# A change to a kernel

A Trainium2 kernel in raw Bass. Each change is traced through the code before it is run; then its result is given, and at the end why.

## The inputs

From the reference program:

~~~python
D_MODEL = 1024
BATCH = 1
SEQ = 512
DEPTH = 1
MIX_WIDTH = D_MODEL
NSA_WIDTH = MIX_WIDTH // 2
NSA_HEAD_DIM = 64
NSA_HEADS = NSA_WIDTH // NSA_HEAD_DIM
NSA_KV_HEADS = 2
NSA_GROUP = NSA_HEADS // NSA_KV_HEADS
NSA_KV_WIDTH = NSA_KV_HEADS * NSA_HEAD_DIM
CMP_STRIDE = 16
CMP_BLOCK = 2 * CMP_STRIDE
CMP_HIDDEN = 4 * NSA_HEAD_DIM
SEL_BLOCK = 64
N_SELECT = 16
WINDOW = 512
Q_BLOCK = 128
FORCED_SCORE = 1.0e4
MLSTM_WIDTH = MIX_WIDTH - NSA_WIDTH
MLSTM_HEADS = 4
MLSTM_V_DIM = MLSTM_WIDTH // MLSTM_HEADS
MLSTM_QK_DIM = MLSTM_V_DIM // 2
MLSTM_QK_WIDTH = MLSTM_HEADS * MLSTM_QK_DIM
MLSTM_CHUNK = 64
CONV_WIDTH = 4
REL_BUCKETS = 32
REL_MAX_DISTANCE = 128
MEM_TOKENS = 256
XATTN_HEADS = 4
XATTN_HEAD_DIM = D_MODEL // XATTN_HEADS
D_FF = -(-8 * D_MODEL // (3 * 256)) * 256
NORM_EPS = 1e-6
NEG_INF = -1.0e30
IN_WIDTH = sum(IN_SIZES)
IN_OFFSETS = tuple(int(o) for o in np.cumsum(IN_SIZES)[:-1])
DEPTH_2 = 2
N_A = DEPTH_2 // 2
N_B = DEPTH_2 - N_A
N_HEADS = 16
def setup_inputs(seed=0):
    out = dict(first_inputs(seed))
    for name, value in second_inputs(seed + 1).items():
        if name != "x":
            out[name + "_2"] = value
    return out
def setup_inputs(seed=0):
    import zlib
    import numpy as np
    out = dict(_drawn_inputs(seed))
    spreads = {}
    factors = {'cmp_pos_k': 8.0,
     'cmp_pos_v': 6.615,
     'conv_b': 5.522,
     'mlstm_norm': 3.57,
     'mix_norm_post': 3.404,
     'xattn_norm_pre': 4.263,
     'mem_norm': 2.747,
     'xattn_norm_post': 4.194,
     'ffn_norm_pre': 3.757,
     'ffn_norm_post': 5.925,
     'ffn1_norm_2': 8.0,
     'mix_norm_2': 8.0,
     'ffn2_norm_2': 8.0,
     'conv_b_pw1_2': 59.51,
     'conv_b_dw_2': 53.205,
     'conv_ln_g_2': 45.592,
     'conv_ln_b_2': 64.0,
     'conv_b_pw2_2': 61.584,
     'kv_norm_2': 26.468,
     'final_norm_2': 8.698}
    for name, (base, spread) in spreads.items():
        noise = np.random.default_rng([zlib.crc32(name.encode()), seed]).standard_normal(out[name].shape)
        drawn = base * np.exp(spread * noise) if base else spread * noise
        out[name] = __import__('jax').numpy.asarray(drawn.astype(out[name].dtype))
    for name, factor in factors.items():
        out[name] = (out[name] * factor).astype(out[name].dtype)
    return out
~~~

## The kernel

This version passes the check below. Parts that the changes do not touch are left out, as marked.

~~~python
import concourse.bass as bass
import numpy as np
from concourse import mybir
from contextlib import ExitStack
P = 128
D, S, MEM, DFF = 1024, 512, 256, 2816
HALF = 256
KC = D // P
FC = DFF // P
TB = S // P
DH = 64
NCMP = S // 16 - 1
GW = 2 * NCMP + 2
TAPS = 31
PAD = TAPS - 1
# ... lines 16 to 22 stand in the diff
UNIT = KC * P
RING = 4
DN_KS = [(0, 8), (8, 8), (16, 6)]
GT, MI, MF = 0, 32, 64
HBM_BIAS = P + S
STAGES = [("in", 24, 24), ("cmp", 8, 0), ("out", 8, 8), ("xkv", 16, 16), ("xq", 8, 8), ("xo", 8, 8),
# ... lines 29 to 31 left out
OPERANDS = [("mix", 8), ("cmp", 2), ("nsa", 4), ("ml", 4), ("mem", 8), ("xq", 8), ("xo", 8),
# ... lines 33 to 48 left out
    found, at = {}, 0
# ... lines 50 to 54 left out
UEND = {n: U0[n] + k for n, k, _ in STAGES}
BEND = {n: B0[n] + b for n, _, b in STAGES}
R0, _ = starts(OPERANDS)
# ... lines 58 to 60 left out
NORM, _ = starts([(n, stats) for n, _, _, stats in NORMS])
# ... lines 62 to 69 left out
class Steps:
    def __init__(self, eng, sem):
        self.eng, self.sem, self.base, self.n = eng, sem, 0, 0
    def done(self, instruction):
        self.eng.wait_ge(self.sem, self.mark(instruction))
# ... lines 75 to 85 left out
def block_program(nc, t, out):
    f32, f32r = mybir.dt.float32, mybir.dt.float32r
    ALU, ACT, AX = mybir.AluOpType, mybir.ActivationFunctionType, mybir.AxisListType
    mult, add, sub, amax, amin = ALU.mult, ALU.add, ALU.subtract, ALU.max, ALU.min
    ctx = ExitStack()
    with ctx:
        def held(stack):
            return lambda name, width, dt=f32: stack.enter_context(nc.sbuf_tensor(name, [P, width], dt))
        sb = held(ctx)
        def sem(name):
            return ctx.enter_context(nc.semaphore(name))
        def dram(name, shape):
            return nc.dram_tensor(name, shape, f32).ap()
# ... lines 99 to 101 left out
        rB = sb("rB", S)
        sq, acc = sb("sq", 2 * S), sb("acc", S)
        t0, t1 = sb("t0", S), sb("t1", S)
# ... lines 105 to 110 stand in the diff
            sq_x = held(ph)("sq_x", 2 * S)
        with ExitStack() as ph:
            p = held(ph)
            qT, kS, kW = p("qT", 4 * S), p("kS", S), p("kW", S)
            v_nsa = p("v_nsa", TB * 2 * P)
# ... lines 116 to 121 stand in the diff
                toep = p2("toep", 8 * S)
                with ExitStack() as r:
                    p3 = held(r)
# ... lines 125 to 127 left out
                onehot, r_bias = qk[:, 0:S + 8], mo[:, 0:HBM_BIAS]
                with ExitStack() as r:
                    p3 = held(r)
                    n_p, pT, pT_cmp = p3("n_p", 4 * 2 * S), p3("pT", 2 * 2 * S), p3("pT_cmp", 2 * S)
# ... lines 132 to 140 stand in the diff
            m_hi, m_lo = p("m_hi", KC * MEM, f32r), p("m_lo", KC * MEM, f32r)
            kx, vx, qx = p("kx", KC * MEM), p("vx", 2 * D), p("qx", KC * S)
            px, pxT = p("px", 3 * MEM), p("pxT", 2 * 2 * S)
        with ExitStack() as ph:
            p = held(ph)
            o_hi, o_lo = p("o_hi", KC * S, f32r), p("o_lo", KC * S, f32r)
            with ExitStack() as q:
                p2 = held(q)
                u_conv, cv = p2("u_conv", KC * (S + PAD)), p2("cv", KC * S)
                diag_w, c_acc = p2("diag_w", 2 * TAPS_PE * P), p2("c_acc", 2 * S)
                c_product, ln_s = p2("c_product", 4 * S), p2("ln_s", S)
            with ExitStack() as q:
                p2 = held(q)
                qkv, v_st = p2("qkv", 2 * 3 * S), p2("v_st", 2 * S)
                s_w, s_keep = p2("s_w", 3 * 2 * S), p2("s_keep", 2 * 2 * S)
                s_rest, s_wT = p2("s_rest", 2 * 2 * R_ROW), p2("s_wT", 2 * 2 * S)
                ident_b, mask_b = held(q)("ident_b", P, mybir.dt.bfloat16), held(q)("mask_b", P, mybir.dt.bfloat16)
# ... lines 158 to 163 stand in the diff
        evacuated = sem("evacuated")
        op_hi, op_lo = sem("op_hi"), sem("op_lo")
        f_hi, f_lo = sem("f_hi"), sem("f_lo")
        squared, summed = sem("squared"), sem("summed")
        stat_done, root_done, r_done = sem("stat_done"), sem("root_done"), sem("r_done")
        vec_in, cst_in, mem_in = sem("vec_in"), sem("cst_in"), sem("mem_in")
        x_in = [sem(f"x_in{i}") for i in range(4)]
        posted = sem("posted")
        y_half, yb_late = sem("y_half"), sem("yb_late")
        x_squared, x_summed = sem("x_squared"), sem("x_summed")
        acted, inner_made, acted_mix, m_out = (sem(n) for n in ("acted", "inner_made", "acted_mix", "ml_out"))
        dve_step, act_step, pe_step = sem("dve_step"), sem("act_step"), sem("pe_step")
        spilled, fetched = ([sem(f"{n}{i}") for i in range(2)] for n in ("spilled", "fetched"))
        rel_in, bias_psum, bias_sb, bias_out, toep_in = (sem(n) for n in ("rel_in", "bias_psum", "bias_sb", "bias_out", "toep_in"))
        v_ready, v_turned, v_stored = sem("v_ready"), sem("v_turned"), sem("v_stored")
        conv_in, gates_in, gates_turned, gates_out = (sem(n) for n in ("conv_in", "gates_in", "gates_turned", "gates_out"))
# ... lines 180 to 187 stand in the diff
            sem("c_" + n) for n in ("glu", "diag", "pe", "taps", "product_made", "product_used", "conv", "cent", "norm", "acc_made",
                                    "sq", "sums"))
        ln_first, ln_s_made, ln_parts, ln_var_made = sem("ln_first"), sem("ln_s_made"), sem("ln_parts"), sem("ln_var_made")
        ln_r_made, ln_spread = sem("ln_r_made"), sem("ln_spread")
        s_v, s_vout, s_qk, s_kept, s_taken, s_scan, s_wt, s_turned, s_wT_made, s_pv, s_const = (
            sem("st_" + n) for n in ("v", "vout", "qk", "kept", "taken", "scan", "wt", "turned", "wT_made", "pv", "const"))
        last_out, out_done, w2_in = sem("last_out"), sem("out_done"), sem("w2_in")
        gb_in, bias_fill, pad_done, gather_part, gates_part, m_abs = (sem(n) for n in ("gb_in", "bias_fill", "pad_done", "gather_part", "gates_part", "ml_abs"))
# ... lines 196 to 206 left out
        def stick_pair(tile, slot, n, row=S, at=0):
            return tile[:, slot * 2 * row:(slot + 1) * 2 * row].rearrange("p (h n) -> p h n", n=row)[:, :, at:at + n]
        def cut(tile, k, w=S):
            return tile[:, bass.ds(k * w, w)]
        def col(name, c=0):
            return vec[:, bass.ds(c + VEC[name], 1)]
        def const(name, rows=P, lo=0, hi=None):
            size = dict(CONSTS)[name]
# ... lines 215 to 220 stand in the diff
            return u_conv[:, c * (S + PAD) + k:c * (S + PAD) + k + S]
        ln_delta, ln_square_of, ln_r = small[:, 40:44], small[:, 44:48], small[:, 48:52]
# ... lines 223 to 229 left out
        def tokens(half, n=HALF):
# ... lines 231 to 241 left out
        def _(sp):
# ... lines 243 to 261 left out
            def stage_down(name, w):
                w = flat(w)
                q0 = U0[name] // RING
                for it in rounds(sp, KC // 4):
                    for j in range(12):
                        k0, kn = DN_KS[j % 3]
                        src = w[bass.ds(4 * it + j // 3, 1), :, k0 * P:(k0 + kn) * P].rearrange("u p n -> (u p) n")
# ... lines 269 to 311 left out
        def _(pe):
# ... lines 313 to 334 left out
                nc.tensor.matmul(bank[7][:, 0:n], const("ones"), acc[:, 0:n], start=True, stop=True).then_inc(stat_done, 1)
# ... lines 336 to 355 left out
                    last = nc.tensor.matmul(bank[b][:, 0:HALF], const("ones"), sq_x[:, half * S + i * HALF:half * S + (i + 1) * HALF],
                                            start=i == 0, stop=i == 1)
# ... lines 358 to 360 left out
                nc.tensor.matmul(bank[b][:, 0:HALF], const("ones"), acc[:, tokens(half)], start=True, stop=True).then_inc(stat_done, 1)
# ... lines 362 to 373 left out
            def dense_after_post(name, hi, lo, operand, post, late):
# ... lines 375 to 377 left out
                for half in range(2):
                    for k in range(KC):
                        pe.wait_ge(op_lo, R0[operand] + KC * half + k + 1)
                        for j in range(4):
# ... lines 382 to 385 left out
                            for m, (w, o) in enumerate(((w_hi, hi), (w_lo, hi), (w_hi, lo))):
                                last = nc.tensor.matmul(bank[j][:, tokens(half)], w[:, at:at + P], half_of(o, k, half),
                                                        start=half == 0 and k == 0 and m == 0, stop=k == KC - 1 and m == 2,
                                                        skip_group_check=True)
# ... lines 390 to 441 left out
            for b in range(22):
# ... lines 443 to 446 left out
                if b - 1 in V_IN:
# ... lines 448 to 452 left out
                    src = (t0, t1)[idx % 2]
# ... lines 454 to 472 left out
            for w in range(2):
                pe.wait_ge(op_lo, R0["cmp"] + w + 1)
                for uu in range(4):
# ... lines 476 to 484 left out
                    last.then_inc(w_used, 1)
# ... lines 486 to 489 left out
            for h in range(2):
                for f in range(2):
                    nc.tensor.matmul(bank[4][h * DH:(h + 1) * DH, 0:NCMP], w2(0, f), hid(0, f, h), start=f == 0, stop=f == 1)
            pe.wait_ge(hid_act, 4)
            pe.wait_ge(gates_out, 1)
            for h in range(2):
                for c in range(4):
                    for f in range(2):
                        at = (2 + f) * GW + h * NCMP
# ... lines 499 to 504 stand in the diff
                for qb in range(TB):
                    for c in range(4):
                        for half in range(2):
                            rs = slice(half * DH, (half + 1) * DH)
                            at = qb * P + c * 32
                            last = nc.tensor.matmul(bank[2 + half][:, at:at + NCMP], qT[rs, c * S + qb * P:c * S + (qb + 1) * P],
# ... lines 511 to 519 left out
            def nsa_scores(s):
                c, qb, br = NSA_ITEMS[s]
                for half in range(2):
                    if s >= 2:
                        pe.wait_ge(n_add, 2 * (s - 2) + half + 1)
                    elif s == 1:
                        pe.wait_ge(k_add, 1 + half)
                    rs = slice(half * DH, (half + 1) * DH)
                    nc.tensor.matmul(bank[2 * (s % 2) + half][:, 0:nsa_n(s)], qT[rs, c * S + qb * P:c * S + (qb + 1) * P],
                                     (kS, kW)[br - 1][rs, 0:nsa_n(s)], start=True, stop=True).then_inc(n_qk, 1)
            def nsa_turn(s):
                qb = NSA_ITEMS[s][1]
                pe.wait_ge(n_pT, s + 1)
                for half in range(2):
                    pe.wait_ge(n_scaled, 2 * s + half + 1)
                    for k in range(qb + 1):
                        last = nc.tensor.transpose(bank[4 + half][:, k * P:(k + 1) * P], nsa_p(s, half, S)[:, k * P:(k + 1) * P], ident)
                last.then_inc(n_turned, 1)
            def nsa_values(s):
# ... lines 539 to 544 stand in the diff
                    for half in range(2):
                        at = k * 2 * P + (br - 1) * P + half * DH
                        src = (s % 2) * 2 * S + half * S + k * P
                        last = nc.tensor.matmul(bank[6 + c % 2][half * DH:(half + 1) * DH, qb * P:(qb + 1) * P], v_nsa[:, at:at + DH],
                                                pT[:, src:src + P], start=first and k == 0, stop=False, skip_group_check=True)
                if done:
                    pe.wait_ge(cmp_out, 2)
                    for half in range(2):
                        at = (half * 4 + c) * DH
# ... lines 554 to 559 stand in the diff
                    nsa_scores(s)
                if s == 1:
                    cmp_turn()
                if 0 <= s - 2 < NI:
# ... lines 564 to 610 stand in the diff
                    last = columns_by_half(bank[j], w[:, at:at + P], o, k * S, S, k == 0 and m == 0,
                                           k == KC - 1 and m == 2)
                return last
            for j in range(4):
                bank_free(B0["out"] + j)
# ... lines 616 to 626 stand in the diff
                    last = out_parts(j, k)
                    if k == KC - 1:
                        last.then_inc(w_used, 1)
# ... lines 630 to 705 left out
                    last = nc.tensor.matmul(bank[7][:], const("ones"), cut(cv, c), start=c == 0, stop=c == 1)
# ... lines 707 to 713 left out
                    last = nc.tensor.matmul(bank[7][:, b:b + 1], cv[:, c * S + b * P:c * S + (b + 1) * P], const("one"),
                                            start=i == 0 and b == 0, stop=i == KC - 1, skip_group_check=True)
# ... lines 716 to 720 left out
                    last = nc.tensor.matmul(bank[6][:, b:b + 1], sq[:, at:at + P], const("one"), start=i == 0 and b == 0,
                                            stop=i == KC - 1, skip_group_check=True)
# ... lines 723 to 833 left out
        def _(act):
            steps = Steps(act, act_step)
# ... lines 836 to 849 left out
            def root(name, dst=rB, n=S, eps="norm_eps"):
# ... lines 851 to 882 left out
            def post_tile(norm, src, dst, gain, c, half=None):
# ... lines 884 to 886 left out
                nc.scalar.activation(dst[:, c * S + at:c * S + at + n], src[:, 0:n], ACT.Copy,
                                     scale=col(gain, c)).then_inc(yb_late if half else evacuated, 1)
            def half_root(name, half, b):
                act.wait_ge(stat_done, NORM[name] + half + 1)
                nc.scalar.activation(rB[:, tokens(half)], bank[b][:, 0:HALF], ACT.Sqrt, scale=1.0 / D,
                                     bias=const("norm_eps")).then_inc(root_done, 1)
            def operand_pair(post, base, gain, half, p):
# ... lines 894 to 898 left out
                dst = cut(sq_x, half) if p == 0 else cut(sq, 1)
# ... lines 900 to 924 left out
            def hidden(w):
                for f in range(2):
                    act.wait_ge(hid_bias, 2 * w + f + 1)
                    at = (2 * w + f) * GW
                    nc.scalar.activation(cmp_h[:, at:at + 2 * NCMP], cmp_h[:, at:at + 2 * NCMP], ACT.Silu,
                                         bias=cmp_h[:, at + 2 * NCMP:at + 2 * NCMP + 1]).then_inc(hid_act, 1)
            for u in range(8):
                split("cmp", 0, 4, u + 2)
                if u == 3:
                    act.wait_ge(m_abs, 2)
                    steps.done(nc.scalar.activation(ml_rows[4], ml_rows[4], ACT.Exp, scale=-1.0))
                    nc.scalar.activation(ml_rows[4], ml_rows[4], ACT.Ln, bias=const("one", 4)).then_inc(m_soft, 1)
                if u == 5:
                    hidden(0)
# ... lines 939 to 944 stand in the diff
            for s in range(NI + 5):
                if s < NI:
                    for half in range(2):
                        act.wait_ge(n_add, 2 * s + half + 1)
                        p = nsa_p(s, half, nsa_n(s))
                        nc.scalar.activation(p, p, ACT.Exp, scale=-1.0, bias=nsa_col(0, s, half),
                                             accum_out=nsa_col(1, s, half)).then_inc(n_exp, 1)
                if s == 1:
                    act.wait_ge(n_turned, 1)
                    nc.scalar.activation(pT_cmp[:], banks[1][:, 0:2 * S], ACT.Copy).then_inc(n_pT, 1)
                r = s - 2
                if 0 <= r < NI:
                    act.wait_ge(n_turned, r + 2)
                    if r >= 2:
                        act.wait_ge(n_pv, r - 1)
# ... lines 960 to 993 stand in the diff
            for u in range(8):
                if u >= 2:
                    split("out", 0, 4, u + 2)
                if u == 0:
                    root("mem", rM, MEM)
# ... lines 999 to 1087 left out
            def products(c, i0, i1):
                p = SHARES[c][0]
                for i in range(i0, i1):
# ... lines 1091 to 1095 left out
                    nc.scalar.activation(cut(c_product, n % 4), conv_tap(c, p + i), ACT.Identity, scale=col("w_dw", c * TAPS + p + i),
                                         bias=col("b_dw", c) if i == 0 else const("zero")).then_inc(c_product_made, 1)
# ... lines 1098 to 1228 left out
        def _(dve):
# ... lines 1230 to 1359 left out
            for b in range(22):
# ... lines 1361 to 1363 left out
                src = bank[b % 4][:]
# ... lines 1365 to 1428 left out
            def hidden_bias(w):
                for f in range(2):
                    dst = cut(cmp_h, 2 * w + f, GW)
                    steps.done(V.tensor_copy(dst, bank[2 * w + f][:, GW:2 * GW]))
                    V.tensor_tensor(dst, bank[2 * w + f][:, 0:GW], dst, add).then_inc(hid_bias, 1)
            row = lambda k: ml_rows[k]
# ... lines 1435 to 1443 left out
            def gate_rows_2():
# ... lines 1445 to 1452 left out
                V.tensor_scalar(row(2), row(2), -1.0, None, mult).then_inc(m_row, 1)
            for u in range(8):
# ... lines 1455 to 1460 left out
                if u == 3 or u == 7:
                    dve.wait_ge(w_used, U0["cmp"] + u + 1)
                    hidden_bias(u // 4)
            V.tensor_reduce(of_group[:], ident.rearrange("p (c j) -> p c j", j=32), AX.X, add).then_inc(k_group, 1)
            dve.wait_ge(cmp_proj, 1)
            V.tensor_copy(kc[:, 0:NCMP], bank[4][:, 0:NCMP]).then_inc(cmp_out, 1)
            dve.wait_ge(k_group, 1)
            values = bank[5][:, 0:P].rearrange("p (h d) -> p h d", d=DH)
# ... lines 1469 to 1474 stand in the diff
            NI = len(NSA_ITEMS)
            def nsa_lo(c):
                dve.wait_ge(op_hi, R0["nsa"] + c + 1)
                V.tensor_tensor(cut(h_lo, c), bank[6 + c % 2][:], cut(h_hi, c).bitcast(f32), sub).then_inc(op_lo, 1)
            def nsa_add(s):
                c, qb, br = NSA_ITEMS[s]
                n = nsa_n(s)
                for half in range(2):
# ... lines 1483 to 1486 left out
                    V.tensor_tensor_reduce(nsa_p(s, half, n), bank[2 * (s % 2) + half][:, 0:n], toep[:, h * S:h * S + n][:, ::-1], -1.0, 3.0e38,
                                           add, amin, nsa_col(0, s, half)).then_inc(n_add, 1)
# ... lines 1489 to 1500 left out
            def cmp_add():
                dve.wait_ge(k_qk, 1)
                dve.wait_ge(k_clear, 1)
                for half in range(2):
                    scores = bank[2 + half][:].rearrange("p (q c j) -> p q c j", c=4, j=32)
                    bias = toep[:].rearrange("p (h j) -> p h j", j=S)[:, 4 * half:4 * half + 4]
                    dst = cmp_p[:, half * S:(half + 1) * S].rearrange("p (q c j) -> p q c j", c=4, j=32)
# ... lines 1508 to 1515 left out
            def cmp_scale():
# ... lines 1517 to 1525 left out
                V.tensor_tensor(blocks, blocks, per_block(factor_of), mult).then_inc(k_exp, 1)
            V.memset(cmp_p, NEG).then_inc(k_clear, 1)
            cmp_add()
            for s in range(NI + 6):
                if s < NI:
# ... lines 1531 to 1533 left out
                if 0 <= s - 1 < NI:
                    nsa_scale(s - 1)
# ... lines 1536 to 1577 stand in the diff
            for u in range(8):
                if u >= 2:
                    split("out", 0, 4, u + 2)
                if u == 1:
                    factor("mem", rM, MEM).then_inc(r_done, 1)
                dve.wait_ge(w_used, U0["out"] + u + 1)
# ... lines 1584 to 1587 left out
            for u in range(8):
# ... lines 1589 to 1591 left out
                dve.wait_ge(w_used, U0["xkv"] + u + 1)
# ... lines 1593 to 1650 left out
            def taps(c, n0, n1):
                p, q, _ = SHARES[c]
                own = c >= KC - 2
                dst = bank[c - (KC - 2)] if own else bank[4 + c % 2]
                for n in range(n0, n1):
# ... lines 1656 to 1663 left out
                    if n == 0 and own:
                        done = V.tensor_scalar(dst[:], conv_tap(c, k), w, None, mult)
                    else:
                        done = V.scalar_tensor_tensor(dst[:], conv_tap(c, k), w, dst[:], mult, add)
# ... lines 1668 to 1734 left out
            def spill(n0, per_round, by=None):
                def after(it, j):
# ... lines 1737 to 1739 left out
                    to = (t0, t1)[j % 2][:]
# ... lines 1741 to 1780 left out
        def _(pool):
            G = nc.gpsimd
# ... lines 1783 to 1785 left out
            def sum_chunks(name, n=S):
# ... lines 1787 to 1790 left out
                for c in range(KC):
                    pool.wait_ge(squared, SQ0[name] + c + 1)
                    pool.wait_ge(summed, base + c + 1)
                    G.tensor_tensor(acc[:, 0:n], acc[:, 0:n], sq[:, (c % 2) * S:(c % 2) * S + n], add).then_inc(summed, 1)
            def sum_post(name):
                pool.wait_ge(stat_done, NORM[name])
                G.memset(acc[:], 0.0).then_inc(summed, 1)
                i = 0
                for half in (None, 0, 1):
                    for c in range(WHOLE[name]) if half is None else range(WHOLE[name], KC):
# ... lines 1801 to 1803 left out
                        G.tensor_tensor(acc[:, cols], acc[:, cols], sq[:, 0:cols.stop - cols.start], add).then_inc(summed, 1)
# ... lines 1805 to 1807 left out
            pool.wait_ge(bias_fill, 1)
            pool.dma_start(bias_dram, r_bias[0:8, :]).then_inc(bias_out, 16)
# ... lines 1810 to 1816 stand in the diff
            sum_chunks("xq")
            sum_post("post_x")
            sum_post("post_ffn")
            sum_chunks("pw1")
            for c in range(KC):
                acc_c = cut(c_acc, c % 2)
                for i in range(1, SHARES[c][1]):
# ... lines 1824 to 1829 left out
                    G.tensor_tensor(acc_c, cut(c_product, (n - 1) % 4) if i == 1 else acc_c, cut(c_product, n % 4),
                                    add).then_inc(c_product_used, 2 if i == 1 else 1)
# ... lines 1832 to 1865 left out
def constants():
    r = np.arange(P)
    one = np.ones((P, P), np.float32)
# ... lines 1869 to 1879 left out
def lay_out(a):
# ... lines 1881 to 1891 left out
    nq, kc, vc, ks, vs, kw, vw, gt, mq, mk, mv, mi, mf, mo = parts
# ... lines 1893 to 1899 left out
    half = lambda m: np.split(m, 2, axis=1)
# ... lines 1901 to 1932 left out
~~~

## The check

Each version is built for the chip and then run in the instruction-level simulator with its race detector on. The run must end, and the outputs must be finite and agree with the reference within bounds. A version can fail by a data race, a semaphore race, a deadlock, NaN or inf, wrong values, a read of memory that it has not written, or a refusal by the build. The simulator fills memory that was never written with NaN and refuses most reads of bytes that still belong to an earlier tile. The race detector takes semaphore waits and drains, with what follows from them, as order. Queue order serves between TensorE's matmuls and transposes, except in the row-tile case below; on another engine it does not order a compute instruction's write after an earlier compute instruction's read, whatever the distance. It also counts as data races, when nothing orders them, two engines on one PSUM bank and 32-partition quadrant, reads included; two matmuls from different row tiles of one tiling mode into one bank and quadrant; and two Pool instructions in which different Q7 cores both read or both write the same 16 partitions, the cores being counted from each operand's start partition. A wait on an engine's compute instruction covers its earlier compute instructions. Most reads of SBUF or PSUM bytes last written under another tensor's name are refused, padding included.

## Change 1, to the kernel above

~~~diff
--- before.py
+++ after.py
@@ -16,7 +16,10 @@
 SHARES = [(7, 11, 13)] * (KC - 2) + [(12, 7, 12)] * 2
 TAPS_PE = max(p for p, _, _ in SHARES)
 NSA_ITEMS = [(c, qb, br) for c in range(4) for qb in range(TB) for br in (1, 2)]
-FACTOR_BANK = [5, 6, 7, 4]
+ML_ITEMS = [(pair, kb) for pair in range(2) for kb in range(TB)]
+ML_AT = [0, S, 2 * S - P, 2 * S + P]
+ML_ROW = 2 * S + 2 * P
+ML_COLUMN_BANK, FACTOR_BANK = [4, 5], [5, 4, 6, 7]
 NEG = -1.0e30
 STICK_ITEMS = [(p, qb) for p in range(KC) for qb in range(TB)]
 R_ROW = S + 8
@@ -105,6 +108,8 @@
         small = sb("small", 64)
         with ExitStack() as h:
             yb_h = held(h)("yb_h", KC * S)
+        with ExitStack() as h:
+            ml_space = held(h)("ml_space", 2 * KC * S)
         h_hi, h_lo = sb("h_hi", KC * S, f32r), sb("h_lo", KC * S, f32r)
         with ExitStack() as ph:
             a_hi, a_lo = held(ph)("a_hi", FC * S, f32r), held(ph)("a_lo", FC * S, f32r)
@@ -116,6 +121,7 @@
             v_ml = p("v_ml", TB * 4 * P)
             qk, mo, gsb = p("qk", 4 * S), p("mo", 4 * S), p("gsb", S)
             gate, kc = p("gate", TB * 24), p("k_cmp", NCMP + 1)
+            ml_col = p("ml_col", 2 * 4 * TB)
             cmp_h, cmp_w2, gbias = p("cmp_h", 4 * GW), p("cmp_w2", 4 * DH), p("gbias", 2)
             with ExitStack() as q:
                 p2 = held(q)
@@ -132,9 +138,9 @@
                     v_cmp, cmp_cols, of_group = p3("v_cmp", 2 * 4 * DH), p3("cmp_cols", 3 * 32), p3("of_group", 4)
             with ExitStack() as q:
                 p2 = held(q)
-                rows = p2("rows", 5 * S)
-                a_col, decay, weight = p2("a_col", TB * 4), p2("decay", 2 * S), p2("weight", 2 * S)
-                diag, floor, h_ml = p2("diag", 2 * P), p2("floor", S), p2("h_ml", 4 * S)
+                decay, weight_sum = p2("decay", 4 * ML_ROW), p2("weight_sum", 4 * S)
+                h_ml, sq_ml = p2("h_ml", 4 * S), p2("sq_ml", 2 * S)
+                floor_2, ml_f, tiny = p2("floor_2", 4 * TB), p2("ml_f", 4 * TB), p2("tiny", 1)
         with ExitStack() as ph:
             p = held(ph)
             yb_x, mem, rM = p("yb_x", KC * S), p("mem", KC * MEM), p("rM", MEM)
@@ -158,6 +164,7 @@
         banks = [ctx.enter_context(nc.psum_tensor(f"bank{i}", [P, 4 * S], f32)) for i in range(2)]
         bank = [banks[i // 4][:, (i % 4) * S:(i % 4 + 1) * S] for i in range(8)]
         bias_dram, qkv_dram = dram("bias_by_distance", (8, HBM_BIAS)), dram("stick_qkv", (KC, P, 3, S))
+        stab_dram = dram("ml_stabilizer", (4, S))
         raw_in = [sem(f"raw_in{i}") for i in range(RING)]
         w_hi_made, w_lo_made = sem("w_hi_made"), sem("w_lo_made")
         w_used = sem("w_used")
@@ -180,8 +187,9 @@
         gathered, hid_done, hid_bias, hid_act, cmp_proj, cmp_out = (sem(n) for n in ("gathered", "hid_done", "hid_bias", "hid_act", "cmp_proj", "cmp_out"))
         n_qk, n_add, n_exp, n_scaled, n_turned, n_pT, n_pv = (sem("nsa_" + n) for n in ("qk", "add", "exp", "scaled", "turned", "pT", "pv"))
         k_qk, k_clear, k_add, k_exp, k_group = (sem("cmp_" + n) for n in ("qk", "clear", "add", "exp", "group"))
-        m_row, m_col, m_colout, m_bc, m_floor, m_qk, m_diag, m_decay, m_weight, m_pv, m_h, m_sq, m_sum, m_root = (
-            sem("ml_" + n) for n in ("row", "col", "colout", "bc", "floor", "qk", "diag", "decay", "weight", "pv", "h", "sq", "sum", "root"))
+        m_row, m_col, m_colout, m_stab_out, m_stab_in, m_masked, m_floor, m_qk, m_decay, m_weight, m_added, m_pv = (
+            sem("ml_" + n) for n in ("row", "col", "colout", "stab_out", "stab_in", "masked", "floor", "qk", "decay", "weight", "added", "pv"))
+        m_h, m_sq, m_den, m_ms, m_var, m_root = (sem("ml_" + n) for n in ("h", "sq", "den", "ms", "var", "root"))
         m_soft, m_inv, m_factor = sem("ml_soft"), sem("ml_inv"), sem("ml_factor")
         x_qk, x_max, x_exp, x_scaled, x_turned, x_pT, x_pv = (sem("x_" + n) for n in ("qk", "max", "exp", "scaled", "turned", "pT", "pv"))
         c_glu, c_diag, c_pe, c_taps, c_product_made, c_product_used, c_conv, c_cent, c_norm, c_acc_made, c_sq, c_sums = (
@@ -215,6 +223,19 @@
             return cst[0:rows, CST[name] + lo:CST[name] + (size if hi is None else hi)]
         ident = const("ident")
         ml_rows = [sq[0:4, 0:S], rB[0:4, :], sq[0:4, S:2 * S], acc[0:4, :], t0[0:4, :], t1[0:4, :]]
+        stab, stab_masked = ml_space[:, 12 * S:16 * S], ml_space[:, 4 * S:8 * S]
+        def ml_decay(i, half):
+            pair, kb = ML_ITEMS[i]
+            at = (2 * pair + half) * ML_ROW + ML_AT[kb]
+            return decay[:, at:at + S - kb * P]
+        def ml_both(i):
+            pair, kb = ML_ITEMS[i]
+            both_rows = decay[:, 2 * pair * ML_ROW:(2 * pair + 2) * ML_ROW].rearrange("p (h n) -> p h n", n=ML_ROW)
+            return both_rows[:, :, ML_AT[kb]:ML_AT[kb] + S - kb * P]
+        def ml_sum(pair):
+            return weight_sum[:, 2 * pair * S:(2 * pair + 2) * S].rearrange("p (h n) -> p h n", n=S)
+        def ml_columns(pair, kind):
+            return bank[ML_COLUMN_BANK[pair]][:, 8 * kind:8 * kind + 8].rearrange("p (h t) -> p h t", t=TB)
         TAP0, PRODUCT0 = ([sum(share[m] for share in SHARES[:c]) for c in range(KC + 1)] for m in (2, 1))
         LN_ORDER = [2, 0, 1, 3, 4, 5, 6, 7]
         def conv_tap(c, k):
@@ -499,6 +520,13 @@
                         last = nc.tensor.matmul(bank[5][32 * c:32 * c + 32, h * DH:(h + 1) * DH], cmp_h[:, at:at + 32], w2(1, f),
                                                 start=f == 0, stop=f == 1, tile_position=(0, 32 * c))
             last.then_inc(cmp_proj, 1)
+            pe.wait_ge(m_row, 1)
+            pe.wait_ge(v_stored, 6)
+            for r, row in enumerate((ml_rows[0], ml_rows[3])):
+                for k in range(TB):
+                    at = 4 * (TB * r + k)
+                    last = nc.tensor.transpose(bank[6][:, at:at + 4], row[:, k * P:(k + 1) * P], ident[0:4, 0:4])
+            last.then_inc(m_col, 1)
             NI = len(NSA_ITEMS)
             def cmp_scores():
                 pe.wait_ge(cmp_out, 1)
@@ -539,6 +567,8 @@
                 c, qb, br = NSA_ITEMS[s]
                 first, done = s % 8 == 0, s % 8 == 7
                 pe.wait_ge(n_pT, s + 2)
+                if s == 0:
+                    pe.wait_ge(m_colout, 1)
                 if first and c >= 2:
                     pe.wait_ge(op_lo, R0["nsa"] + c - 1)
                 for k in range(qb + 1):
@@ -554,6 +584,58 @@
                         last = nc.tensor.matmul(bank[6 + c % 2][half * DH:(half + 1) * DH, :], v_cmp[:, at:at + DH],
                                                 pT_cmp[:, half * S:(half + 1) * S], start=False, stop=True, skip_group_check=True)
                 last.then_inc(n_pv, 1)
+            def ml_scores(i):
+                pair, kb = ML_ITEMS[i]
+                if i >= 2:
+                    pe.wait_ge(m_weight, i - 1)
+                else:
+                    pe.wait_ge(n_add, 2 * (NI - 2 + i) + 2)
+                    pe.wait_ge(acted_mix, 8)
+                k_at, q_at = (2 + pair) * S + kb * P, pair * S
+                for half in range(2):
+                    rs = slice(half * DH, (half + 1) * DH)
+                    last = nc.tensor.matmul(bank[2 * (i % 2) + half][:, 0:S - kb * P], qk[rs, k_at:k_at + P],
+                                            qk[rs, q_at + kb * P:q_at + S], start=True, stop=True)
+                last.then_inc(m_qk, 1)
+            def ml_values(i):
+                pair, kb = ML_ITEMS[i]
+                pe.wait_ge(m_weight, i + 1)
+                if i == 0:
+                    pe.wait_ge(op_lo, R0["nsa"] + 4)
+                elif kb == 0:
+                    pe.wait_ge(m_h, 2)
+                    pe.wait_ge(m_sq, 2)
+                for half in range(2):
+                    at = kb * 4 * P + (2 * pair + half) * P
+                    last = nc.tensor.matmul(bank[6 + half][:, kb * P:S], v_ml[:, at:at + P], ml_decay(i, half), start=kb == 0,
+                                            stop=kb == 3, skip_group_check=True)
+                last.then_inc(m_pv, 1)
+            def ml_denominators(pair):
+                pe.wait_ge(m_added, 3 * pair + 3)
+                if pair:
+                    pe.wait_ge(m_out, 1)
+                for half in range(2):
+                    for k in range(TB):
+                        src = ml_decay(4 * pair, half)[:, 0:P] if k == 0 else ml_sum(pair)[:, half, k * P:(k + 1) * P]
+                        last = nc.tensor.matmul(ml_columns(pair, 0)[:, half, k:k + 1], src, const("one"), start=half == 0 and k == 0,
+                                                stop=True, skip_group_check=True)
+                last.then_inc(m_den, 1)
+            def ml_squares(pair):
+                pe.wait_ge(m_sq, 2 * pair + 2)
+                for half in range(2):
+                    for k in range(TB):
+                        last = nc.tensor.matmul(ml_columns(pair, 1)[:, half, k:k + 1], sq_ml[:, half * S + k * P:half * S + (k + 1) * P],
+                                                const("one"), start=False, stop=True, skip_group_check=True)
+                last.then_inc(m_ms, 1)
+            def ml_factor(hd):
+                pe.wait_ge(m_inv, hd // 2 + 1)
+                if hd >= 2:
+                    pe.wait_ge(m_h, hd + 1)
+                for k in range(TB):
+                    f = ml_f[:, TB * hd + k:TB * hd + k + 1].to_broadcast([P, P])
+                    last = nc.tensor.matmul(bank[FACTOR_BANK[hd]][:, k * P:(k + 1) * P], f, ident, start=k == 0, stop=k == TB - 1,
+                                            skip_group_check=True)
+                last.then_inc(m_factor, 1)
             cmp_scores()
             for s in range(NI + 3):
                 if s < NI:
@@ -564,47 +646,18 @@
                     nsa_turn(s - 2)
                 if s >= 3:
                     nsa_values(s - 3)
-            pe.wait_ge(m_row, 1)
-            pe.wait_ge(acted_mix, 8)
-            pe.wait_ge(op_lo, R0["nsa"] + 4)
-            for k in range(TB):
-                last = nc.tensor.transpose(bank[2][:, 4 * k:4 * k + 4], ml_rows[0][:, k * P:(k + 1) * P], ident[0:4, 0:4])
-            last.then_inc(m_col, 1)
-            pe.wait_ge(m_colout, 1)
-            def ml_values(i):
-                hd, kb = divmod(i, TB)
-                pe.wait_ge(m_weight, i + 1)
-                if kb == 0 and hd >= 2:
-                    pe.wait_ge(m_h, hd - 1)
-                n = S - kb * P
-                src = weight[:, (i % 2) * S:(i % 2) * S + n]
-                at = kb * 4 * P + hd * P
-                nc.tensor.matmul(bank[4 + hd % 2][:, kb * P:S], v_ml[:, at:at + P], src, start=kb == 0, stop=kb == 3)
-                nc.tensor.matmul(bank[6 + hd % 2][:, kb * P:S], const("ones"), src, start=kb == 0,
-                                 stop=kb == 3).then_inc(m_pv, 1)
-            for i in range(16):
-                hd, kb = divmod(i, TB)
-                if kb == 0:
-                    if hd:
-                        pe.wait_ge(m_decay, 4 * hd)
-                        pe.wait_ge(m_floor, hd)
-                    pick = const("pick", 4, hd * P, (hd + 1) * P)
-                    nc.tensor.matmul(bank[0][:], pick, ml_rows[2], start=True, stop=True)
-                    nc.tensor.matmul(bank[1][:], pick, ml_rows[3], start=True, stop=True).then_inc(m_bc, 1)
-                if i >= 2:
-                    pe.wait_ge(m_weight, i - 1)
-                rs = slice((hd % 2) * DH, (hd % 2 + 1) * DH)
-                k_at, q_at = (2 + hd // 2) * S + kb * P, (hd // 2) * S
-                nc.tensor.matmul(bank[2 + i % 2][:, 0:S - kb * P], qk[rs, k_at:k_at + P], qk[rs, q_at + kb * P:q_at + S],
-                                 start=True, stop=True).then_inc(m_qk, 1)
-                if i >= 1:
-                    ml_values(i - 1)
-            ml_values(15)
-            pe.wait_ge(m_h, 4)
-            for hd in range(4):
-                pe.wait_ge(m_sq, hd + 1)
-                last = nc.tensor.matmul(bank[4][0:4, :], const("to_row", P, 4 * hd, 4 * hd + 4), cut(rows, hd), start=hd == 0, stop=hd == 3)
-            last.then_inc(m_sum, 1)
+                if s >= NI + 1:
+                    ml_scores(s - NI - 1)
+            for i in range(6):
+                ml_values(i)
+                ml_scores(i + 2)
+                if i == 3:
+                    ml_denominators(0)
+                    ml_squares(0)
+            ml_factor(0)
+            ml_factor(1)
+            ml_values(6)
+            ml_values(7)
             def out_parts(j, k):
                 at = j * UNIT + k * P
                 for m, (w, o) in enumerate(((w_hi, h_hi), (w_lo, h_hi), (w_hi, h_lo))):
@@ -616,11 +669,12 @@
                 pe.wait_ge(w_lo_made, U0["out"] + j + 1)
                 for k in range(4):
                     out_parts(j, k)
-                if j == 1:
-                    pe.wait_ge(m_inv, 1)
-                    for hd in range(4):
-                        nc.tensor.matmul(bank[FACTOR_BANK[hd]][:], const("pick", 4, hd * P, (hd + 1) * P), rows[0:4, 4 * S:5 * S],
-                                         start=True, stop=True).then_inc(m_factor, 1)
+                if j == 0:
+                    ml_denominators(1)
+                    ml_squares(1)
+                if j == 2:
+                    ml_factor(2)
+                    ml_factor(3)
             for k in range(4, KC):
                 pe.wait_ge(op_lo, R0["ml"] + k - 3)
                 for j in range(4):
@@ -939,6 +993,29 @@
             hidden(1)
             for u in (8, 9):
                 split("cmp", 0, 4, u + 2)
+            def ml_decays(i):
+                pair, kb = ML_ITEMS[i]
+                if i == 0:
+                    act.wait_ge(m_colout, 1)
+                    act.wait_ge(m_stab_in, 16)
+                    act.wait_ge(m_masked, 1)
+                for half in range(2):
+                    hd = 2 * pair + half
+                    dst, a = ml_decay(i, half), ml_col[:, 4 * kb + hd:4 * kb + hd + 1]
+                    at = hd * S + kb * P
+                    last = nc.scalar.activation(dst[:, 0:P], stab_masked[:, at:at + P], ACT.Exp, bias=a)
+                    if kb < 3:
+                        last = nc.scalar.activation(dst[:, P:S - kb * P], stab[:, at + P:(hd + 1) * S], ACT.Exp, bias=a)
+                last.then_inc(m_decay, 1)
+            def ml_square(hd):
+                nc.scalar.activation(cut(sq_ml, hd % 2), bank[6 + hd % 2][:], ACT.Square).then_inc(m_sq, 1)
+            def ml_root(pair):
+                act.wait_ge(m_var, pair + 2)
+                f = ml_f[:, 8 * pair:8 * pair + 8]
+                nc.scalar.activation(f, f, ACT.Sqrt, scale=1.0 / P, bias=tiny[:]).then_inc(m_root, 1)
+            def ml_high(hd):
+                act.wait_ge(m_out, hd + 1)
+                nc.scalar.activation(cut(h_hi, 4 + hd), cut(h_ml, hd), ACT.Copy).then_inc(op_hi, 1)
             act.wait_ge(k_add, 4)
             nc.scalar.activation(cmp_p, cmp_p, ACT.Exp).then_inc(k_exp, 1)
             NI = len(NSA_ITEMS)
@@ -960,34 +1037,24 @@
                     n = nsa_n(r)
                     dst = pT[:, (r % 2) * 2 * S:(r % 2 + 1) * 2 * S].rearrange("p (h n) -> p h n", n=S)[:, :, 0:n]
                     nc.scalar.activation(dst, banks[1][:, 0:2 * S].rearrange("p (h n) -> p h n", n=S)[:, :, 0:n], ACT.Copy).then_inc(n_pT, 1)
+                if s == NI + 3:
+                    ml_decays(0)
                 r = s - 4
                 if r >= 0 and r % 8 == 7:
                     act.wait_ge(n_pv, r + 1)
                     nc.scalar.activation(cut(h_hi, r // 8), bank[6 + r // 8 % 2][:], ACT.Copy).then_inc(op_hi, 1)
-            for i in range(16):
-                hd, kb = divmod(i, TB)
-                dst = decay[:, (i % 2) * S:(i % 2 + 1) * S]
-                if i >= 2:
-                    act.wait_ge(m_weight, i - 1)
-                act.wait_ge(m_diag, i + 1)
-                last = nc.scalar.activation(dst[:, 0:P], diag[:, (i % 2) * P:(i % 2 + 1) * P], ACT.Exp)
-                if kb < 3:
-                    last = nc.scalar.activation(dst[:, P:S - kb * P], bank[0][:, (kb + 1) * P:S], ACT.Exp,
-                                                bias=a_col[:, 4 * kb + hd:4 * kb + hd + 1])
-                last.then_inc(m_decay, 1)
-                if kb == 3:
-                    if hd:
-                        act.wait_ge(m_h, hd)
-                    nc.scalar.activation(floor[:], bank[1][:], ACT.Exp).then_inc(m_floor, 1)
-            for hd in range(4):
-                act.wait_ge(m_h, hd + 1)
-                nc.scalar.activation(cut(rows, hd), cut(h_ml, hd), ACT.Square).then_inc(m_sq, 1)
-            act.wait_ge(m_sum, 1)
-            nc.scalar.activation(rows[0:4, 4 * S:5 * S], bank[4][0:4, :], ACT.Sqrt, scale=1.0 / P,
-                                 bias=const("norm_eps", 4)).then_inc(m_root, 1)
-            for hd in range(4):
-                act.wait_ge(m_out, hd + 1)
-                nc.scalar.activation(cut(h_hi, 4 + hd), cut(h_ml, hd), ACT.Copy).then_inc(op_hi, 1)
+            for i in range(1, 8):
+                ml_decays(i)
+            nc.scalar.activation(floor_2[:], ml_col[:, 4 * TB:8 * TB], ACT.Exp, scale=2.0).then_inc(m_floor, 1)
+            for pair in range(2):
+                act.wait_ge(m_pv, 4 * pair + 4)
+                if pair:
+                    act.wait_ge(m_ms, 1)
+                for half in range(2):
+                    ml_square(2 * pair + half)
+                ml_root(pair)
+                for half in range(2):
+                    ml_high(2 * pair + half)
             act.wait_ge(mem_in, 16)
             for c in range(KC):
                 chunk("mem", c, c, "mem_norm", mem, m_hi, MEM)
@@ -1469,6 +1536,8 @@
             for c in range(4):
                 last = V.tensor_scalar(v_cmp[:].rearrange("p (h c d) -> p h c d", c=4, d=DH)[:, :, c], values, of_group[:, c:c + 1], None, mult)
             last.then_inc(cmp_out, 1)
+            dve.wait_ge(m_col, 1)
+            V.tensor_copy(ml_col[:], bank[6][:, 0:8 * TB]).then_inc(m_colout, 1)
             for u in (6, 7, 8, 9):
                 split("cmp", 0, 4, u + 2)
             dve.wait_ge(toep_in, 16)
@@ -1536,42 +1605,74 @@
                 r = s - 5
                 if r >= 0 and r % 8 == 7:
                     nsa_lo(r // 8)
-            dve.wait_ge(m_col, 1)
-            V.tensor_copy(a_col[:], bank[2][:, 0:16]).then_inc(m_colout, 1)
-            dve.wait_ge(m_colout, 1)
-            def ml_finish(hd):
-                dve.wait_ge(m_pv, 4 * hd + 4)
-                dve.wait_ge(m_floor, hd + 1)
-                steps.done(V.scalar_tensor_tensor(t0[:], bank[6 + hd % 2][:], -1.0, floor[:], mult, amax))
-                steps.done(V.tensor_tensor(t0[:], bank[6 + hd % 2][:], t0[:], amax))
-                steps.done(V.reciprocal(t0[:], t0[:]))
-                V.tensor_tensor(cut(h_ml, hd), bank[4 + hd % 2][:], t0[:], mult).then_inc(m_h, 1)
-            for i in range(16):
-                hd, kb = divmod(i, TB)
-                dve.wait_ge(m_bc, hd + 1)
-                if i >= 2:
-                    dve.wait_ge(m_decay, i - 1)
-                V.scalar_tensor_tensor(diag[:, (i % 2) * P:(i % 2 + 1) * P], bank[0][:, kb * P:(kb + 1) * P],
-                                       a_col[:, 4 * kb + hd:4 * kb + hd + 1], const("not_after"), add, add).then_inc(m_diag, 1)
-                n = S - kb * P
+            def ml_weight(i):
+                pair, kb = ML_ITEMS[i]
                 dve.wait_ge(m_qk, i + 1)
                 dve.wait_ge(m_decay, i + 1)
-                if i >= 2:
-                    dve.wait_ge(m_pv, i - 1)
-                V.scalar_tensor_tensor(weight[:, (i % 2) * S:(i % 2) * S + n], bank[2 + i % 2][:, 0:n], DH ** -0.5,
-                                       decay[:, (i % 2) * S:(i % 2) * S + n], mult, mult).then_inc(m_weight, 1)
-                if kb == 1 and hd:
-                    ml_finish(hd - 1)
-            ml_finish(3)
-            dve.wait_ge(m_root, 1)
-            V.reciprocal(rows[0:4, 4 * S:5 * S], rows[0:4, 4 * S:5 * S]).then_inc(m_inv, 1)
-            dve.wait_ge(acted_mix, 8)
-            for hd in range(4):
+                z = banks[0][:, (i % 2) * 2 * S:(i % 2 + 1) * 2 * S].rearrange("p (h n) -> p h n", n=S)[:, :, 0:S - kb * P]
+                V.scalar_tensor_tensor(ml_both(i), z, DH ** -0.5, ml_both(i), mult, mult).then_inc(m_weight, 1)
+            def ml_add(i):
+                pair, kb = ML_ITEMS[i]
+                to = ml_sum(pair)[:, :, kb * P:S]
+                if kb == 1:
+                    before = ml_both(i - 1)[:, :, P:S]
+                else:
+                    before = to
+                    dve.wait_ge(m_added, 3 * pair + kb - 1)
+                dve.wait_ge(m_weight, i + 1)
+                V.tensor_tensor(to, before, ml_both(i), add).then_inc(m_added, 1)
+            def ml_gain(hd):
+                V.scalar_tensor_tensor(cut(h_ml, hd), bank[6 + hd % 2][:], col("mlstm_norm", hd), cut(mo, hd), mult, mult).then_inc(m_h, 1)
+            def ml_variance(pair):
+                f = ml_f[:, 8 * pair:8 * pair + 8].rearrange("p (h t) -> p h t", t=TB)
+                least = floor_2[:].rearrange("p (t h) -> p h t", h=4)[:, 2 * pair:2 * pair + 2]
+                dve.wait_ge(m_den, pair + 1)
+                dve.wait_ge(m_floor, 1)
+                steps.done(V.tensor_copy(f, ml_columns(pair, 0)))
+                steps.done(V.tensor_tensor(f, f, f, mult))
+                steps.done(V.tensor_tensor(f, f, least, amax))
+                steps.done(V.tensor_scalar(f, f, 1e36, P * 1e-6, amin, mult))
+                dve.wait_ge(m_ms, pair + 1)
+                V.tensor_tensor(f, f, ml_columns(pair, 1), add).then_inc(m_var, 1)
+            def ml_inverse(pair):
+                dve.wait_ge(m_root, pair + 1)
+                f = ml_f[:, 8 * pair:8 * pair + 8]
+                V.reciprocal(f, f).then_inc(m_inv, 1)
+            def ml_out(hd):
                 dve.wait_ge(m_factor, hd + 1)
-                steps.done(V.scalar_tensor_tensor(cut(h_ml, hd), cut(h_ml, hd), col("mlstm_norm", hd), bank[FACTOR_BANK[hd]][:], mult, mult))
-                V.tensor_tensor(cut(h_ml, hd), cut(h_ml, hd), cut(mo, hd), mult).then_inc(m_out, 1)
+                V.tensor_tensor(cut(h_ml, hd), cut(h_ml, hd), bank[FACTOR_BANK[hd]][:], mult).then_inc(m_out, 1)
+            def ml_low(hd):
                 dve.wait_ge(op_hi, R0["ml"] + hd + 1)
                 V.tensor_tensor(cut(h_lo, 4 + hd), cut(h_ml, hd), cut(h_hi, 4 + hd).bitcast(f32), sub).then_inc(op_lo, 1)
+            dve.wait_ge(m_decay, 1)
+            V.memset(tiny[:], 1e-37).then_inc(m_var, 1)
+            for i in range(5):
+                ml_weight(i)
+                if 1 <= i <= 3:
+                    ml_add(i)
+            dve.wait_ge(m_pv, 4)
+            dve.wait_ge(acted_mix, 8)
+            for hd in range(2):
+                ml_gain(hd)
+            ml_variance(0)
+            ml_weight(5)
+            ml_add(5)
+            ml_inverse(0)
+            for i in (6, 7):
+                ml_weight(i)
+                ml_add(i)
+            for hd in range(2):
+                ml_out(hd)
+            for hd in range(2):
+                ml_low(hd)
+            dve.wait_ge(m_pv, 8)
+            for hd in (2, 3):
+                ml_gain(hd)
+            ml_variance(1)
+            ml_inverse(1)
+            for hd in (2, 3):
+                ml_out(hd)
+                ml_low(hd)
             dve.wait_ge(mem_in, 16)
             for c in range(KC):
                 lo_part("mem", c, "mem_norm", mem, m_hi, m_lo, MEM)
@@ -1810,7 +1911,15 @@
             pool.wait_ge(bias_out, 16)
             pool.dma_start(toep[:].rearrange("p (h n) -> p h n", n=S),
                            bass.AP(tensor=bias_dram.tensor, offset=1, ap=[[1, P], [HBM_BIAS, 8], [1, S]])).then_inc(toep_in, 16)
-            pool.wait_ge(op_lo, R0["ml"] + 4)
+            pool.wait_ge(m_row, 1)
+            pool.dma_start(stab_dram, ml_rows[2]).then_inc(m_stab_out, 16)
+            pool.wait_ge(m_stab_out, 16)
+            pool.wait_ge(w_used, UEND["in"])
+            pool.dma_start(stab, bass.AP(tensor=stab_dram.tensor, offset=0, ap=[[0, P], [1, 4 * S]])).then_inc(m_stab_in, 16)
+            pool.wait_ge(m_stab_in, 16)
+            G.tensor_tensor(stab_masked.rearrange("p (b n) -> p b n", n=P), stab.rearrange("p (b n) -> p b n", n=P),
+                            const("not_after").unsqueeze(1).to_broadcast([P, 4 * TB, P]), add).then_inc(m_masked, 1)
+            pool.wait_ge(m_pv, 8)
             pool.dma_start(mem[:], t["mem"].rearrange("p c n -> p (c n)")).then_inc(mem_in, 16)
             sum_chunks("mem", MEM)
             sum_chunks("post_mix")
~~~

### Trace

1. The hunks in order.
 - Constants: `ML_ITEMS`, `ML_AT`, `ML_ROW`; `FACTOR_BANK` becomes [5,4,6,7].
 - `ml_space` (16S) is allocated and released before `h_hi`/`h_lo`; `ml_col` (32 columns) is added.
 - The mLSTM scope is rebuilt: `decay` 10S, `weight_sum` 4S, `h_ml` 4S, `sq_ml` 2S, `floor_2`, `ml_f`, `tiny`.
 - `stab_dram`, semaphores and views are added.
 - PE: transposes into bank 6; a wait in `nsa_values`; `ml_scores` (banks 0-3), `ml_values` (6, 7), `ml_denominators`/`ml_squares` (4, 5), `ml_factor`; the `out` interleave.
 - ACT: decays, `floor_2`, squares, roots, high parts.
 - DVE: `ml_col` copy, weights, sums, gain, variance, out, low.
 - Pool: stabilizer round trip through DRAM, mask, and a new wait before the `mem` load.

2. Aliases of `ml_space`. It sits where `h_hi` (0..8S) and `h_lo` (8S..16S) sit, so `stab` is `h_lo` chunks 4-7 and `stab_masked` is `h_hi` chunks 4-7. Does the load overwrite operands in use? `pool.wait_ge(w_used, UEND["in"])` stands before it, so the `in` stage has finished with them. The later `ml_high(hd)` waits `m_out`, whose DVE instruction follows `ml_weight(7)` and its `m_decay` 8, so all decay reads are over. `ml_low` comes later on that same DVE chain. This closes.

3. Stabilizer values. `m_row` 1 precedes the DRAM write, `m_stab_out` 16 the read back, `m_stab_in` 16 the mask, and ACT waits `m_colout`, `m_stab_in` and `m_masked`. With kb = 0, 1, 2, 3 the decay pieces lie at 0, 512, 896, 1152 with widths 512, 384, 256, 128, ending at 1280 = `ML_ROW`. Indices close.

4. Aliases of the rebuilt scope. `toep` holds 0..8S, `n_p` 8..16S, `pT` 16..20S, `pT_cmp` from 20S. Decays of pair 0 end at 2560, inside `toep` (4096); ACT has waited the last `n_add`. Pair 1 runs to 5120, into `n_p`; ACT has waited `n_turned` NI+1. `tiny` lies in `pT_cmp`, which `nsa_values(31)` reads. Is `dve.wait_ge(m_decay, 1)` enough? `ml_decays(0)` is issued before ACT's wait for `n_pv` 32, so not alone. But DVE's own `nsa_lo(3)` waits `op_hi` R0["nsa"]+4, issued after `n_pv` 32. That line closes it.

5. Column banks. `ml_denominators(0)` starts bank 4 only at half 0, k 0; the bank's bits are cleared there, so the other columns, and those of `ml_squares`, overwrite. `ml_factor(0)` and `ml_factor(1)` wait `m_inv` 1, after DVE has read bank 4. `ml_denominators(1)` in bank 5 waits `m_out` 1, the read of factor 0. `ml_factor(2)` waits `m_h` 3, and `m_inv` 2 implies `m_ms` 2 and `m_sq` 4. These close.

6. Waits by hand for a cycle. PE at i=3 issues `ml_values(3)`, `ml_scores(5)` after `m_weight` 4, the denominators after `m_added` 3, and the squares after `m_sq` 2. DVE supplies weights 0-4 and adds 1-3 without needing any of that beyond `m_qk` 5. `ml_values(4)` needs `m_h` 2 and `m_sq` 2, which need nothing of PE beyond `m_pv` 4. `ml_variance(0)` brings `m_var` to 2 (the memset was 1), the root follows, `m_inv` 1, `ml_factor(0)` and `ml_factor(1)`, `m_out` 2, then `op_hi`. Pair 1 runs likewise inside `out`. No cycle is found.

7. Banks 6 and 7 after `ml_values`. ACT runs
 `act.wait_ge(m_pv, 4 * pair + 4)` and then `nc.scalar.activation(cut(sq_ml, hd % 2), bank[6 + hd % 2][:], ACT.Square)`.
 DVE runs `dve.wait_ge(m_pv, 4)`, `dve.wait_ge(acted_mix, 8)` and then `V.scalar_tensor_tensor(cut(h_ml, hd), bank[6 + hd % 2][:], ...)`.
 For hd = 0 both read bank 6, all 128 partitions. Does anything order the two reads?

8. Tested from ACT's side: between `ml_decays(7)` and `ml_square(0)` stand the `floor_2` activation and the `m_pv` 4 wait. No wait names `m_h`, and `m_pv` 4 follows from `m_weight` 4, before `ml_gain(0)`. Tested from DVE's side: before `ml_gain(0)` stand `m_qk` and `m_decay` up to 5, `m_pv` 4 and `acted_mix` 8; none is `m_sq`. The `m_decay` 5 wait covers only ACT work before the squares. So the two reads are unordered, and both start on the same `m_pv` 4. The removed code had ACT square `h_ml` in SBUF after `act.wait_ge(m_h, hd + 1)`, and that wait went with it.

9. For pair 1, ACT waits `m_pv` 8 and `m_ms` 1, and DVE waits `m_pv` 8. `m_ms` 1 belongs to pair 0, and `ml_square(2)` and `ml_gain(2)` again both read bank 6 with neither `m_h` 3 nor `m_sq` 3 awaited between them. hd = 1 and 3 do the same on bank 7.

10. Is a read against a read harmless? The Trainium skill's PSUM page says two different engines on one bank and quadrant at once raise a collision, ScalarE read with VectorE read included, and that the colliding readers mostly get wrong data. The check also counts reads. The NSA code shows the ordered form: `nsa_lo` reads the bank only after `op_hi` from ACT's copy.

11. Remaining places. The `mem` load lands on `v_ml` (yb_x fills the 8S before it), whose last reader is `ml_values(7)`; `m_pv` 8 covers it. `m_hi` reaches `mo` at chunk 7, after ACT's wait for `m_out` 4, so `ml_gain` is over. `ml_scores(0)` and `ml_scores(1)` wait the last `n_add` of their banks. `ml_weight` has one PSUM input, which is legal. `m_colout` protects bank 6 before `nsa_values(0)`. No fault is found here.

12. Weighing. The indices, aliases and waits elsewhere hold on the printed lines. The ACT square and the DVE gain on banks 6 and 7 are unordered on every schedule, in both pairs, and the race detector should report them as a PSUM bank conflict before values are compared. The forecast is a data race.

Verdict before the run: it fails with a data race (chance of passing: 4 in 100).

### Result

The version failed with a data race.

~~~text
PsumBankConflict: PSUM bank conflict (core 0): DVE READ(bank1) and the earlier Activation READ(bank1) both use PSUM bank 6, partitions 0-31, and nothing orders them: the earlier instruction is Activation instruction #202 and engine DVE is only synchronized with Activation instructions through #190.
Prior Instruction I-17242 : ACT Activation wait:S[ml_pv]>=4 out=[dt.float32@sq_ml_set:[[1024, 128], [1, 512]]] in=[dt.float32@bank1_set+1024:[[2048, 128], [1, 512]], 0, 1, 0] func=ActivationFunctionType.Square  update:S[ml_sq]++1
Current Instruction I-20663 : DVE TensorScalarPtr wait:S[acted_mix]>=8 out=[dt.float32@h_ml_set:[[2048, 128], [1, 512]]] in=[dt.float32@bank1_set+1024:[[2048, 128], [1, 512]], dt.float32@vec_set+436:[[472, 128], [1, 1]], dt.float32@mo_set:[[2048, 128], [1, 512]]] op0=AluOpType.mult reverse0=False op1=AluOpType.mult reverse1=False apply_transpose=False is_tensor_scalar_addr=False is_scalar_tensor_tensor=True is_tensor_tensor_scan=False negate_second_output=False  update:S[ml_h]++1
~~~

## Trying a fix

Steps 7 to 9 found the reported fault: ACT's Square and DVE's `ml_gain(0)` (the `acted_mix` wait) read bank 6 unordered. `ml_variance` slips likewise: after `m_den`, its copy reads bank 4 or 5 while `ml_squares` may write that bank. Both need waits.

~~~diff
--- before.py
+++ after.py
@@ -1623,4 +1623,5 @@
                 V.tensor_tensor(to, before, ml_both(i), add).then_inc(m_added, 1)
             def ml_gain(hd):
+                dve.wait_ge(m_sq, hd + 1)
                 V.scalar_tensor_tensor(cut(h_ml, hd), bank[6 + hd % 2][:], col("mlstm_norm", hd), cut(mo, hd), mult, mult).then_inc(m_h, 1)
             def ml_variance(pair):
@@ -1628,4 +1629,5 @@
                 least = floor_2[:].rearrange("p (t h) -> p h t", h=4)[:, 2 * pair:2 * pair + 2]
                 dve.wait_ge(m_den, pair + 1)
+                dve.wait_ge(m_ms, pair + 1)
                 dve.wait_ge(m_floor, 1)
                 steps.done(V.tensor_copy(f, ml_columns(pair, 0)))
@@ -1633,5 +1635,4 @@
                 steps.done(V.tensor_tensor(f, f, least, amax))
                 steps.done(V.tensor_scalar(f, f, 1e36, P * 1e-6, amin, mult))
-                dve.wait_ge(m_ms, pair + 1)
                 V.tensor_tensor(f, f, ml_columns(pair, 1), add).then_inc(m_var, 1)
             def ml_inverse(pair):
~~~

`m_sq` at `hd + 1` puts each gain after the square of its bank, and `m_ms` puts the denominator copy after the last column write. No cycle follows: the squares need `m_pv`, and for pair 1 `m_ms` 1 and `m_out` 2, all supplied before `ml_gain(2)`; `m_ms` was already awaited inside `ml_variance`. No space is added. The remaining risk is a later fault in pair 1 or the `mem` stage that the first report hid. Chance of passing: 83 in 100.

The patched version passed the check.

The patched version passed, which bears out the reported fault and the two waits together; it was not run on a chip. It cures the fault. No run tested the moved `m_ms` wait alone, but the printed lines need it. Given up is the overlap of `ml_squares` with DVE's copy and the floor arithmetic on `f`. A square and a gain on different banks, 6 and 7, may still overlap. No other place to mend is seen.

## Why change 1 failed

The check counts two engines on one PSUM bank and quadrant, reads included. The Trainium skill's PSUM page agrees for the chip, so reads that overlap there raise an error and mostly return wrong data (not run). The same rule covers a PE write to other columns of a bank that DVE reads, hence the `m_ms` wait. Before the change, ACT squared `h_ml` in SBUF, after waiting for `m_h`, and read neither bank 6 nor bank 7 for it.

The trace in hindsight. Steps 7 to 9 decided it, by searching both engines for a wait between the two reads and finding none. Step 10 was settled by the result: read against read counts.

Step 5, "These close.", is false, and so is step 12, "waits elsewhere hold on the printed lines". Step 5 followed which column bits are cleared, but not when DVE's copy of the denominators may meet the writes of `ml_squares`, which wait on PE for `m_sq` alone. The run of the change stopped before that place, so no message reports this second race. In the patched version `dve.wait_ge(m_ms, pair + 1)` stands before the copy.

To carry over. When a change makes two engines read or write one PSUM bank and quadrant, look for a wait, direct or through a chain of waits over other engines, that puts one access after the other has finished. Do this whatever the columns, since a PE write to other columns of that bank and quadrant still conflicts with a read of it.
